# A change to a kernel

A Trainium2 kernel in raw Bass. Each change is traced through the code before it is run; then its result is given, and at the end why.

## The inputs

From the reference program:

~~~python
D_MODEL = 1024
BATCH = 1
SEQ = 512
DEPTH = 2
GRID_W = 64
CTX_LEN = 256
HEAD_DIM = 64
N_MIXERS = 4
GROUP_HEADS = D_MODEL // (N_MIXERS * HEAD_DIM)
GROUP_WIDTH = GROUP_HEADS * HEAD_DIM
KV_HEADS = GROUP_HEADS // 2
KV_WIDTH = KV_HEADS * HEAD_DIM
Q_BLOCK = 128
WINDOW = 128
ROPE_THETA = 10000.0
GLA_DK = HEAD_DIM // 2
GLA_KW = GROUP_HEADS * GLA_DK
GLA_GATE_RANK = 16
GLA_GATE_TAU = 16.0
GLA_CHUNK = 64
MLSTM_CHUNK = 64
D_FF = 4 * D_MODEL
N_MOD = 6
EPS = 1e-6
NEG = -1e30
IN_SPLITS = (GROUP_WIDTH, KV_WIDTH, KV_WIDTH,
             GROUP_WIDTH, KV_WIDTH, KV_WIDTH,
             GLA_KW, GLA_KW, GROUP_WIDTH, GROUP_WIDTH, 2 * GLA_GATE_RANK,
             GROUP_WIDTH, GROUP_WIDTH, GROUP_WIDTH, GROUP_WIDTH,
             2 * GROUP_HEADS, 2 * GROUP_HEADS)
IN_WIDTH = sum(IN_SPLITS)
kernel_name = 'hybrid_parallel_heads_dit_block'
_drawn_inputs = setup_inputs
def setup_inputs(seed: int = 0) -> dict:
    key = jax.random.key(seed)
    ks = jax.random.split(key, 24)
    f32 = jnp.float32
    nrm = lambda k, shape, s: jax.random.normal(k, shape, f32) * s
    D = D_MODEL
    return {
        'x': nrm(ks[0], (BATCH, SEQ, D), 1.0),
        'c': nrm(ks[1], (BATCH, D), 1.0),
        'ctx': nrm(ks[2], (BATCH, CTX_LEN, D), 1.0),
        'c_ctx': nrm(ks[3], (D,), 1.0),
        'w_mod': nrm(ks[4], (DEPTH, D, N_MOD * D), 0.5 * D ** -0.5),
        'b_mod': nrm(ks[5], (DEPTH, N_MOD * D), 0.02),
        'g_norm1': 1.0 + nrm(ks[6], (DEPTH, D), 0.02),
        'g_norm2': 1.0 + nrm(ks[7], (DEPTH, D), 0.02),
        'w_in': nrm(ks[8], (DEPTH, D, IN_WIDTH), D ** -0.5),
        'g_q_a': 1.0 + nrm(ks[9], (DEPTH, HEAD_DIM), 0.02),
        'g_k_a': 1.0 + nrm(ks[10], (DEPTH, HEAD_DIM), 0.02),
        'g_q_b': 1.0 + nrm(ks[11], (DEPTH, HEAD_DIM), 0.02),
        'g_k_b': 1.0 + nrm(ks[12], (DEPTH, HEAD_DIM), 0.02),
        'sink_b': nrm(ks[13], (DEPTH, GROUP_HEADS), 0.5),
        'w_gla_gate': nrm(ks[14], (DEPTH, 2, GLA_GATE_RANK, GLA_KW), GLA_GATE_RANK ** -0.5),
        'b_gla_gate': nrm(ks[15], (DEPTH, 2, GLA_KW), 0.1),
        'g_gla_out': 1.0 + nrm(ks[16], (DEPTH, HEAD_DIM), 0.02),
        'b_mlstm_i': nrm(ks[17], (DEPTH, 2, GROUP_HEADS), 0.1),
        'b_mlstm_f': 3.0 + nrm(ks[18], (DEPTH, 2, GROUP_HEADS), 0.5),
        'g_mlstm_out': 1.0 + nrm(ks[19], (DEPTH, HEAD_DIM), 0.02),
        'w_out': nrm(ks[20], (DEPTH, D, D), D ** -0.5),
        'w_mlp1': nrm(ks[21], (DEPTH, D, D_FF), D ** -0.5),
        'w_mlp2': nrm(ks[22], (DEPTH, D_FF, D), D_FF ** -0.5),
    }
def setup_inputs(seed=0):
    import zlib
    import numpy as np
    out = dict(_drawn_inputs(seed))
    spreads = {}
    factors = {'g_norm1': 6.718,
     'g_norm2': 4.381,
     'g_q_a': 8.0,
     'g_k_a': 8.0,
     'g_q_b': 8.0,
     'g_k_b': 8.0,
     'sink_b': 8.0,
     'b_gla_gate': 8.0,
     'g_gla_out': 8.0,
     'b_mlstm_i': 64.0,
     'g_mlstm_out': 64.0}
    for name, (base, spread) in spreads.items():
        noise = np.random.default_rng([zlib.crc32(name.encode()), seed]).standard_normal(out[name].shape)
        drawn = base * np.exp(spread * noise) if base else spread * noise
        out[name] = __import__('jax').numpy.asarray(drawn.astype(out[name].dtype))
    for name, factor in factors.items():
        out[name] = (out[name] * factor).astype(out[name].dtype)
    return out
~~~

## The kernel

This version passes the check below. Parts that the changes do not touch are left out, as marked.

~~~python
import numpy as np
import concourse.bass as bass
from concourse import mybir
F32 = mybir.dt.float32
F32R = mybir.dt.float32r
BF16 = mybir.dt.bfloat16
U8 = mybir.dt.uint8
ALU = mybir.AluOpType
ACT = mybir.ActivationFunctionType
AX_X = mybir.AxisListType.X
P = 128
D_MODEL = 1024
SEQ = 512
CTX = 256
T = SEQ + CTX
DEPTH = 2
GRID_W = 64
HD = 64
KD = D_MODEL // P
TILES = T // P
LAT_TILES = SEQ // P
GLA_DK = 32
GATE_RANK = 16
GLA_TAU = 16.0
# ... lines 25 to 30 left out
IN_SLOTS = 12
OUT_SLOTS = D_MODEL // WC
QUARTERS = 4
BLOCKS = 4
PROJ = IN_SLOTS + OUT_SLOTS
# ... lines 36 to 38 left out
FEATS = 13
# ... lines 40 to 69 left out
ORDER = ((4, 5, 0, 1, 2, 3), (5, 4, 3, 2, 1, 0))
LEVELS = (64, 32, 16, 8, 4, 2, 1)
C_IDENT, C_BLOCK, C_SWAP = 0, P, 2 * P
C_COS = 3 * P
# ... lines 74 to 80 stand in the diff
C_ALL = C_RIGHT + P
V_C = 0
# ... lines 83 to 95 left out
    def add(self, k=1):
        self.n += k
        return self.at(0)
# ... lines 99 to 109 left out
def build(nc, x_in, ctx_in, w_big, w_mod, vecs, consts, gla_gate, rows, out):
    def place(name, off, shape, dt=F32):
        return nc.alloc_sbuf_tensor_at(name, [P] + list(shape), dt, offset=off)
    base = (nc.sbuf_base + 63) // 64 * 64
    cur = [base]
    def keep(name, shape, dt=F32):
        size = int(np.prod(shape)) * {F32: 4, F32R: 4, BF16: 2, U8: 1}[dt]
        off = cur[0]
        cur[0] += (size + 31) // 32 * 32
        return place(name, off, shape, dt)
    RX = cur[0]
# ... lines 121 to 126 left out
    cst = keep("cst", [C_KEEP])
    ones = keep("ones", [1])
    lmask = keep("lmask", [8, P], U8)
    ident_b = keep("ident_b", [P], BF16)
    m_left = keep("m_left", [P], BF16)
# ... lines 132 to 137 stand in the diff
    modt = [modall[:, l * 2 * 48:(l + 1) * 2 * 48] for l in range(DEPTH)]
    gs = keep("gs", [KD, 2])
    mod_acc_at = cur[0]
    mod_part = keep("mod_part", [WC])
    csw = keep("csw", [KD, 32])
    wg = keep("wg", [2, P])
# ... lines 144 to 156 left out
    dcb = keep("dcb", [4, TILES])
    col = keep("col", [TILES, 2, 4, 4])
    ident = cst[:, C_IDENT:C_IDENT + P]
    block = cst[:, C_BLOCK:C_BLOCK + P]
    swap = cst[:, C_SWAP:C_SWAP + P]
    cos = cst[:, C_COS:C_COS + SEQ]
    sin = cst[:, C_SIN:C_SIN + SEQ]
# ... lines 164 to 169 stand in the diff
    RU = RS + KD * TB
    RV = RU + 16 * TB
    END = RV + 6 * 260 * 4 + 6 * 256 * 4 + 6 * 512 * 4
    assert END <= nc.sbuf_usable_end, (END, nc.sbuf_usable_end)
    h_hi = place("h_hi", RH, [KD, T], F32R)
    h_lo = place("h_lo", RS, [KD, T], F32R)
# ... lines 176 to 189 left out
    ft = [None] * FEATS
    v_ab = place("v_ab", RU + 6 * TB, [TILES, 256])
    for i in range(6):
        ft[i] = place(f"ft{i}", RU + i * TB, [T])
    for i in range(6, FEATS):
        ft[i] = place(f"ft{i}", RU + (i + 2) * TB, [T])
    SPARE = RU + 15 * TB
    vd1 = place("vd1", RV, [TILES, 4, 65])
# ... lines 198 to 238 left out
    st = [place(f"st{i}", RX + 5 * TB + i * 2048, [SEQ]) for i in range(2)]
# ... lines 240 to 247 left out
    r1 = place("r1", RU + 4 * TB, [T])
    r2 = place("r2", RU + 5 * TB, [T])
    lsf = place("lsf", SPARE, [T])
    bb = [place(f"bb{d}", RU + (6 + d) * TB, [T]) for d in range(2)]
    eqk = [place(f"eqk{b}", RV + 6 * 516 * 4 + b * 2 * TB, [2, T]) for b in range(2)]
# ... lines 253 to 259 stand in the diff
    o += 8192
    vw = place("vw", o, [2, 4, 65])
    o += 2080
    t1 = place("t1", o, [2, 4, 65])
    t2 = place("t2", o + 2080, [2, 4, 65])
    hh = place("hh", o + 4160, [2, 4, 64])
    cst_d = place("cst_d", o + 6208, [2, 2, 2, 65])
    dd = place("dd", o + 8288, [2, 4])
    rd = place("rd", o + 8320, [2, 4])
# ... lines 269 to 272 left out
    ps = nc.alloc_psum_tensor("ps", [P, 4096], F32)
# ... lines 274 to 280 left out
    def bank(b, a=0, n=512):
        return ps[:, b * 512 + a:b * 512 + a + n]
    def heads_of(nt):
        return ps[:, 2048:4096].rearrange("p (h c) -> p h c", h=4)[:, :, 0:nt * P]
    def pair(g, a=0, n=1024):
        return bank(2 * (g % 2), a, n)
    S = {}
    def sem(name):
        if name not in S:
            S[name] = nc.alloc_semaphore(name)
        return S[name]
    def tile_landed(name):
        return sem(f"tile_landed{('11', '12', '21', '22').index(name)}")
    def cols(j, n=1):
        return slice(j * P, (j + n) * P)
    def bc(ap, n):
        return ap.unsqueeze(2).to_broadcast([ap.shape[0], ap.shape[1], n])
# ... lines 298 to 332 left out
    def key_span(m, j):
# ... lines 334 to 341 left out
        if j > 0:
            masks.append((m_left, lo))
# ... lines 344 to 349 stand in the diff
        return sem("w_landed"), 16 * (w + 1)
    def slot_done(w):
        l = min(w // PROJ, 1)
        s_ = w - PROJ * l
        return l * (2 * PROJ - 1 + 2 * PHASES * QUARTERS) + 2 * (s_ + 1) - (1 if s_ >= 1 else 0)
# ... lines 355 to 381 left out
    def n_q(l):
        return T if l < DEPTH - 1 else SEQ
# ... lines 384 to 405 left out
    with blk:
# ... lines 407 to 497 left out
                        sp.wait_ge(sem("big_done"), big1(q_before, P_before, 1))
# ... lines 499 to 503 left out
                    sp.wait_ge(sem("big_done"), slot_done(w0 + IN_SLOTS))
# ... lines 505 to 540 left out
                sp.wait_ge(sem("big_done"), slot_done(w0 + IN_SLOTS))
# ... lines 542 to 572 left out
                        sp.wait_ge(sem("big_done"), bigs.at(2 * op_user_before(P_) + 2 + 2 * PHASES * ahead))
# ... lines 574 to 656 left out
        def _(gp):
# ... lines 658 to 669 left out
            def T_(name):
                return c.setdefault(name, Tally())
            def gla_step(l, q):
# ... lines 673 to 689 left out
                elif 0 <= x < 12:
                    li = (x - 1) // 2 + 2
                    if li >= 3:
                        gp.wait_ge(sem("lev_done"), 16 * l + 2 * (li - 1))
# ... lines 694 to 701 left out
            def finish_c(l):
                nj = n_q(l) // P
                yc = y_c[:, 0:nj, :]
                gp.wait_ge(sem("yc_ready"), TILES * l + nj)
                gp.wait_ge(sem("oc_done"), TILES * l + nj)
                nc.gpsimd.tensor_tensor(sq_c[:, 0:nj, :], yc, yc, ALU.mult).then_inc(sem("sqc_ready"), 1)
                gp.wait_ge(sem("gate_ready"), 2 * l + 1)
                gp.wait_ge(sem("sqc_ready"), 2 * l + 1)
                nc.gpsimd.tensor_tensor(yc, yc, ro[:, 0:nj, 0:256], ALU.mult).then_inc(sem("sqc_ready"), 1)
                gp.wait_ge(sem("sqc_ready"), 2 * (l + 1))
# ... lines 712 to 717 stand in the diff
                    gp.wait_ge(sem("y_hi"), 8 * l + k + 1)
                    nc.gpsimd.tensor_tensor(yT_lo[:, k, 0:n], yT_ab[:, k, 0:n], yT_hi[:, k, 0:n].bitcast(F32),
                                            ALU.subtract).then_inc(sem("yab_lo"), 1)
            for l in range(DEPTH):
                if l == 1:
                    low(l * PROJ + 1, 0)
                    gp.wait_ge(sem("h_ready"), KD + 6)
# ... lines 725 to 730 stand in the diff
        def _(act):
            big = Tally()
            w_n = Tally()
            c = {}
            def T_(name):
                return c.setdefault(name, Tally())
            def split_hi(w, i=None):
# ... lines 738 to 740 left out
                if i is not None:
                    act.wait_ge(land, i * 64 + n)
                    act.wait_ge(sem("big_done"), i * 16 + slot_done(w - 2))
                else:
                    act.wait_ge(land, n)
                    if PROJ <= w < PROJ + 2:
                        act.wait_ge(sem("big_done"), slot_done(PROJ - 1) + 2 * PHASES * QUARTERS - 2 * (PROJ + 1 - w))
                    elif w >= 2:
                        act.wait_ge(sem("big_done"), slot_done(w - 2))
                nc.scalar.activation(w_hi[w % 2][:], raw[0][:], ACT.Copy).then_inc(sem("hi_ready"), 1)
            stage_n = [0]
            def stage_end():
                act.drain().then_inc(sem("stage_done"), 1)
                stage_n[0] += 3
                act.wait_ge(sem("stage_done"), stage_n[0])
            own = Tally()
            def step(ins):
                ins.then_inc(sem("act_step"), 1)
                act.wait_ge(sem("act_step"), own.add())
# ... lines 760 to 762 left out
            nc.scalar.activation(cs[:, :, 1], vcol[0][:, V_CC:V_CC + KD], ACT.Exp,
                                 scale=-1.0).then_inc(sem("c_exp"), 1)
# ... lines 765 to 783 left out
            def norm_mlp(l, n_t, high_w):
# ... lines 785 to 788 left out
                for th in range(2):
                    at = slice(th * h, (th + 1) * h)
                    step(nc.scalar.activation(tmp[3][:, at], bank(4, th * h, h), ACT.Ln, bias=eps[:, 0:1],
                                              scale=1.0 / D_MODEL))
                    nc.scalar.activation(tmp[3][:, at], tmp[3][:, at], ACT.Exp,
                                         scale=-0.5).then_inc(sem("rstd_ready"), 1)
# ... lines 795 to 898 left out
                    act.wait_ge(sem("r_raw"), l + 1)
# ... lines 900 to 971 left out
            def in_proj(l):
                scale = {6: GLA_DK ** -0.5, 10: HD ** -0.5, 11: HD ** -0.5}
                pending = None
                for s in range(IN_SLOTS):
                    for m in range(2):
# ... lines 977 to 986 left out
                        if (s, m) in FEAT_OF:
                            f, g = FEAT_OF[s, m], group_of(s, m)
                            n = n_q(l) if f in Q_FEATS else T
                            act.wait_ge(sem("big_done"), big.at(0))
# ... lines 991 to 993 left out
                            else:
                                ins = nc.scalar.activation(ft[f][:, 0:n], pair(g, 0, n), ACT.Copy,
                                                           scale=scale.get(f, 1.0))
# ... lines 997 to 1000 left out
            def attention(l):
# ... lines 1002 to 1005 left out
                act.wait_ge(sem("big_done"), big.at(0))
# ... lines 1007 to 1014 left out
                def evac(u):
# ... lines 1016 to 1027 left out
                    nc.scalar.activation(probT[u % 2][:, 8:8 + n_lat, :], bank(6, 0, n_lat * P).rearrange(
                        "p (k t) -> p k t", t=P), ACT.Copy).then_inc(sem("eb_ready"), 1)
                for u, (m, j, p) in enumerate(pairs):
# ... lines 1031 to 1043 left out
                    if u == GATE_U + 2:
                        act.wait_ge(sem("msc_ready"), l + 1)
                        rsqrt_mean(ms_c[:, 0:n_q(l) // P * 4]).then_inc(sem("rstdc_ready"), 1)
                evac(n - 1)
                T_("nba").add(n), T_("nbb").add(n), T_("trc").add(n), T_("pv").add(n)
# ... lines 1049 to 1076 stand in the diff
                def high(k, src, ready):
                    act.wait_ge(*ready)
                    nc.scalar.activation(yT_hi[:, k, 0:n], src, ACT.Copy).then_inc(sem("y_hi"), 1)
                stage = (sem("stage_done"), stage_n[0])
# ... lines 1081 to 1100 left out
                    act.wait_ge(sem("big_done"), big1(q, P_ - 2, c_ if P_ < A_PHASES else 1))
                elif q > 0:
                    act.wait_ge(sem("big_done"), big1(q - 1, A_PHASES + B_SLOTS - 2 + P_, 1))
                else:
                    act.wait_ge(sem("big_done"), slot_done(2 * PROJ - 2 + P_))
# ... lines 1106 to 1109 left out
                        act.wait_ge(sem("big_done"), big1(0, P_ - 3, 1))
# ... lines 1111 to 1123 left out
                        act.wait_ge(sem("big_done"), big1(q, P_, c_))
# ... lines 1125 to 1127 left out
                        act.wait_ge(sem("big_done"), big1(q, P_, c_))
# ... lines 1129 to 1159 left out
                act.wait_ge(sem("big_done"), big.at(2 * (P_ - 2) + c_ + 1))
                nc.scalar.activation(chunk(w_hi[r], c_), src, ACT.Copy).then_inc(sem("mw_hi"), 1)
            def mlp_quarter(l, n_t, first, last, norm_next=False):
# ... lines 1163 to 1166 left out
                    act.wait_ge(sem("big_done"), big.at(2 * u + 2))
# ... lines 1168 to 1188 left out
                        act.wait_ge(sem("big_done"), big.at(2 * P_ + c_ + 1))
# ... lines 1190 to 1192 left out
                            act.wait_ge(sem("big_done"), big.at(2 * P_ + c_ + 1))
# ... lines 1194 to 1225 left out
                if norm_next:
                    split_hi(PROJ)
                    square_x(13, 0)
                    rstd(slice(HALF, T), bank(5, 0, HALF))
# ... lines 1230 to 1236 stand in the diff
                if l == 0:
                    T_("acc").add(TILES)
                    split_hi(0)
                norm(l, 1, T, x_total)
# ... lines 1241 to 1248 left out
                for s in range(OUT_SLOTS):
# ... lines 1250 to 1252 left out
                    elif s == 2 and l == 0:
                        act.wait_ge(sem("big_done"), slot_done(w0 + IN_SLOTS + 2))
# ... lines 1255 to 1295 left out
        def _(dve):
            c = {}
            def T_(name):
                return c.setdefault(name, Tally())
            big = Tally()
            own = Tally()
            def step(ins):
                ins.then_inc(sem("dve_step"), 1)
                dve.wait_ge(sem("dve_step"), own.add())
            stage_n = [0]
            def stage_end():
                dve.drain().then_inc(sem("stage_done"), 1)
                stage_n[0] += 3
                dve.wait_ge(sem("stage_done"), stage_n[0])
# ... lines 1310 to 1324 left out
            def make_masks():
                dve.wait_ge(sem("masks_landed"), 16)
# ... lines 1327 to 1332 stand in the diff
                v.tensor_scalar(p_before[:], cload[:, C_RIGHT - C_KEEP:C_RIGHT - C_KEEP + P], BIG, None, ALU.mult)
            mod_n = Tally()
            sum_n = Tally()
            def mod_out(s, i=None, src=bank(6, 0, 4)):
# ... lines 1337 to 1345 left out
                v.tensor_tensor(a.rearrange("p (m c) -> p m c", c=2), src.rearrange("p (m c) -> p m c", c=2),
                                bc(b, 2), ALU.add).then_inc(sem("mod_out"), 1)
# ... lines 1348 to 1440 left out
            def in_proj(l):
                pending = None
                for s in range(IN_SLOTS):
                    for m in range(2):
# ... lines 1445 to 1458 left out
                                tokens(l, s, m)
# ... lines 1460 to 1466 stand in the diff
                j0, n = token_tiles(l, s, m)
                src = pair(g, 0, n * 256).rearrange("p (j c) -> p j c", j=n)
                if s == VAB_SLOT:
                    dve.wait_ge(sem("qe_ready"), 2 * (l + 1))
                    dst = v_ab[:, j0:j0 + n, :]
# ... lines 1472 to 1479 left out
            def gla_step(l, q):
# ... lines 1481 to 1495 left out
                elif q == 13:
# ... lines 1497 to 1499 left out
                    for d in range(2):
                        v.tensor_copy(dex[:, d, :], ends[d])
                        last = v.tensor_tensor(ex[:, d, :].rearrange("p (j t) -> p j t", t=P), bc(ends[d], P),
# ... lines 1503 to 1525 left out
                elif 0 <= x < 16:
# ... lines 1527 to 1533 left out
                    if x == 3:
                        dve.wait_ge(sem("snap_ready"), 5 * (l + 1))
                        st = snap[:].rearrange("p d j (h c) -> p (d j) h c", c=64)
# ... lines 1537 to 1614 left out
            def mlstm_gates(l, part):
                gates = ft[12]
# ... lines 1617 to 1628 left out
                elif part == 1:
# ... lines 1630 to 1634 left out
                    for j in range(TILES):
                        f0, f1 = gates[64:68, cols(j)], gates[96:100, cols(j)][:, ::-1]
                        v.tensor_tensor_scan(f0, one, f0, 0.0, ALU.mult, ALU.add)
                        last = v.tensor_tensor_scan(f1, one1, f1, 0.0, ALU.mult, ALU.add)
                    step(last)
                elif part in (2, 3):
                    if part == 2:
                        step(v.tensor_tensor(r1[R, :], gates[R, :], gates[F, :], ALU.subtract))
                    for s in range(TILES // 2 * (part - 2), TILES // 2 * (part - 1)):
                        for d in range(2):
# ... lines 1645 to 1649 left out
                            last = v.tensor_tensor_scan(m_, a_, a_, mp[r, j:j + 1], ALU.max, ALU.max)
                        step(last)
                        if s < TILES - 1:
                            for d in range(2):
# ... lines 1654 to 1657 left out
                                last = v.tensor_tensor(mp[r, jn:jn + 1], gates[f, e:e + 1], gates[r, e:e + 1], ALU.add)
                            step(last)
                if part == 3:
                    v.tensor_copy(mend[0:4, :], tt(gates[0:4, :])[:, :, P - 1])
                    step(v.tensor_copy(mend[32:36, :], tt(gates[32:36, :])[:, :, 0]))
                    v.tensor_tensor(tt(r1[64:100, :]), tt(r1[R, :]), bc(mend[R, :], P), ALU.subtract)
# ... lines 1664 to 1669 stand in the diff
                step(v.tensor_copy(gqk[:, 1:4:2], g4[:, 1:4:2]))
                v.tensor_scalar(nsink[:], rowc[:, 0:4], -1.0, None, ALU.mult)
            def turned(l, i):
                if i == 0:
                    dve.wait_ge(sem("oc_done"), TILES * l + n_q(l) // P)
# ... lines 1675 to 1680 left out
                v.tensor_tensor(rt[i % 3][:], rt[i % 3][:], st[i % 2][:], ALU.add).then_inc(sem("turned"), 1)
# ... lines 1682 to 1691 left out
            def attention(l):
# ... lines 1693 to 1736 left out
                for u in range(n + 2):
# ... lines 1738 to 1749 left out
                    if u == GATE_U:
                        nj = n_q(l) // P
                        dve.wait_ge(sem("sqc_ready"), 2 * l + 1)
                        v.tensor_reduce(ms_c[:, 0:nj * 4], sq_c[:, 0:nj, :].rearrange("p j (h c) -> p (j h) c", c=64),
                                        AX_X, ALU.add).then_inc(sem("msc_ready"), 1)
                    if u == GATE_U + 2:
                        dve.wait_ge(sem("sigmoid_ready"), 3 * (l + 1))
# ... lines 1757 to 1807 stand in the diff
                            v.tensor_tensor(dst, dst, hh[:, d], ALU.add).then_inc(sem("yd_ready"), 1)
                        else:
# ... lines 1810 to 1816 stand in the diff
                yd = y_d[:, 0:nj, :]
                def low(k):
                    dve.wait_ge(sem("y_hi"), 8 * l + k + 1)
                    v.tensor_tensor(yT_lo[:, k, 0:n], bank(4 + 2 * (k % 2), 0, n),
                                    yT_hi[:, k, 0:n].bitcast(F32), ALU.subtract).then_inc(sem("y_lo"), 1)
# ... lines 1822 to 1827 left out
                yd = yd.rearrange("p j (h c) -> p (j h) c", c=64)
                v.tensor_tensor(yd, yd, bc(ms_d[:, 0:nj * 4], 64), ALU.mult).then_inc(sem("d_ready"), 1)
                for k in range(4, 8):
                    low(k)
            def residual(l, n_t, k, ga):
                mt = modt[l][:].rearrange("p (m c) -> p m c", c=2)
                dve.wait_ge(sem("big_done"), big.add())
# ... lines 1835 to 1892 left out
                        dve.wait_ge(sem("big_done"), big1(0, P_ - 3, 1))
# ... lines 1894 to 1913 left out
                    dve.wait_ge(sem("big_done"), big1(q, 0, 0))
# ... lines 1915 to 1934 left out
                    dve.wait_ge(sem("big_done"), big1(q, P_, c_))
# ... lines 1936 to 1943 left out
                    dve.wait_ge(sem("big_done"), big1(q, A_PHASES + g // 2, g % 2))
# ... lines 1945 to 2005 left out
                    dve.wait_ge(sem("big_done"), big.at(2 * u + 2))
# ... lines 2007 to 2056 left out
                    dve.wait_ge(sem("big_done"), big.at(2 * P_ + c_ + 1))
# ... lines 2058 to 2074 left out
                    dve.wait_ge(sem("big_done"), big.at(PHASES * part + 2 + c_ + 1))
# ... lines 2076 to 2252 left out
        def _(pe):
            c = {}
            def T_(name):
                return c.setdefault(name, Tally())
# ... lines 2257 to 2259 left out
                pe.drain().then_inc(sem("stage_done"), 1)
                stage_n[0] += 3
                pe.wait_ge(sem("stage_done"), stage_n[0])
# ... lines 2263 to 2327 left out
                            ins.then_inc(sem("big_done"), 1)
# ... lines 2329 to 2338 left out
                        ins.then_inc(sem("big_done"), 1)
# ... lines 2340 to 2502 left out
                            ins.then_inc(sem("big_done"), 1)
# ... lines 2504 to 2592 left out
                T_("exp").add(2 * n), T_("yab").add(n // 2), T_("ec").add(n)
            def mlstm(l):
# ... lines 2595 to 2655 stand in the diff
                    pe.wait_ge(sem("y_lo"), 4 * l + k - 5)
                at = 4 + 2 * (k % 2)
                for j in range(n_q(l) // P):
# ... lines 2659 to 2683 left out
                                    ins.then_inc(sem("big_done"), 1)
# ... lines 2685 to 2741 left out
                        ins.then_inc(sem("big_done"), 1)
# ... lines 2743 to 2755 left out
                        ins.then_inc(sem("big_done"), 1)
# ... lines 2757 to 2815 left out
                    ins.then_inc(sem("big_done"), 1)
# ... lines 2817 to 2894 left out
def _in_columns():
# ... lines 2896 to 2904 left out
    gates = -np.ones(P, dtype=np.int64)
# ... lines 2906 to 2917 left out
def _constants():
# ... lines 2919 to 2931 left out
    col = (t % GRID_W).astype(np.float32)
    ang = np.concatenate([row[:, None] * inv, col[:, None] * inv], axis=-1).astype(np.float32)
    idx = (p % HD) // 2
    c[:, C_COS:C_COS + SEQ] = np.cos(ang).T[idx]
    c[:, C_SIN:C_SIN + SEQ] = np.sin(ang).T[idx]
    for d in range(2):
# ... lines 2938 to 2945 stand in the diff
        same = (s_ // (2 * h)) == (t_ // (2 * h))
        c[:, C_LEVEL + (i + 1) * P:C_LEVEL + (i + 2) * P] = same & ((s_ // h) != (t_ // h))
# ... lines 2948 to 2989 left out
~~~

## The check

Each version is built for the chip and then run in the instruction-level simulator with its race detector on. The run must end, and the outputs must be finite and agree with the reference within bounds. A version can fail by a data race, a semaphore race, a deadlock, NaN or inf, wrong values, a read of memory that it has not written, or a refusal by the build. The simulator fills memory that was never written with NaN and refuses most reads of bytes that still belong to an earlier tile.

## Change 1, to the kernel above

~~~diff
--- before.py
+++ after.py
@@ -74,7 +74,8 @@
 C_SIN = C_COS + SEQ
 C_SEL = C_SIN + SEQ
 C_HM = C_SEL + 8
-C_KEEP = C_HM + 8
+C_GROUP = C_HM + 8
+C_KEEP = C_GROUP + 2
 C_LEVEL = C_KEEP
 C_LEFT = C_LEVEL + 8 * P
 C_RIGHT = C_LEFT + P
@@ -132,6 +133,7 @@
     m_right = keep("m_right", [P], BF16)
     p_after = keep("p_after", [P], BF16)
     p_before = keep("p_before", [P], BF16)
+    of_group = keep("of_group", [2], F32R)
     vcol = [keep("vcol0", [V_ALL]), keep("vcol1", [LV1])]
     cs = keep("cs", [KD, 2])
     modall = keep("modall", [DEPTH * 2 * 48])
@@ -164,6 +166,7 @@
     sel = cst[:, C_SEL:C_SEL + 8]
     hm8 = cst[:, C_HM:C_HM + 4]
     row2 = cst[:, C_HM + 4:C_HM + 6]
+    row4 = cst[:, C_HM + 4:C_HM + 8]
     TB = T * 4
     RH = cur[0]
     RS = RH + KD * TB
@@ -253,7 +256,8 @@
     sacc = place("sacc", RX, [4, T])
     snap = place("snap", RX + 4 * TB, [2, TILES, 256])
     qe = [ft[6], ft[7]]
-    qdb = place("qdb", RS, [4, T])
+    row_parts = place("row_parts", RU + 14 * TB, [T], F32R)
+    spread = [place("spread0", RH + 6 * TB, [3, 4, P], F32R), place("spread1", RU + 8 * TB, [3, 4, P], F32R)]
     ktd = place("ktd", RS + 4 * TB, [TILES, 256])
     o = RU
     wb = [place(f"wb{b}", o + b * 4096, [2, 4, P]) for b in range(2)]
@@ -344,6 +348,18 @@
         if j < LAT_TILES - 1:
             masks.append((m_right, 512 - P))
         return lo, list(range(k0, k1 + 1)) + [4, 5], masks
+    def reads(l, s):
+        return l == 0 or ORDER[0][s] < LAT_TILES
+    def out_n(l, s, d):
+        return 2 * TILES * l + 2 * (s - 2 * l) + d + 1
+    def inter_n(l, s, d):
+        return 2 * (TILES - 1) * l + 2 * (s - 1 - l) + d + 1
+    def step_n(l, s, d):
+        return 2 * (TILES - 1) * l + 2 * s + d + 1
+    def qk_of(d):
+        return ps[:, 2 * 512:4 * 512].rearrange("p (f a b t) -> p a b f t", f=2, a=2, b=2)[:, d]
+    def inflow_d(d):
+        return bank(4 + d, 260, 130).rearrange("p (b c) -> p b c", b=2)
     MLP_1 = 2 * PROJ
     N_W = MLP_1
     def landed(w):
@@ -712,6 +728,25 @@
                 gp.wait_ge(sem("rstdc_ready"), l + 1)
                 yc = yc.rearrange("p j (h c) -> p (j h) c", c=64)
                 nc.gpsimd.tensor_tensor(yc, yc, bc(ms_c[:, 0:nj * 4], 64), ALU.mult).then_inc(sem("c_ready"), 1)
+            def spread_rows(l):
+                gp.wait_ge(sem("rows_split"), l + 1)
+                gp.wait_ge(sem("big_done"), slot_done(l * PROJ + IN_SLOTS - 1))
+                for j in range(n_q(l) // P):
+                    if j == 3:
+                        gp.wait_ge(sem("msc_ready"), l + 1)
+                    ins = nc.gpsimd.tensor_tensor(spread[j // 3][:, j % 3], row_parts[:, cols(j)].bitcast(F32).unsqueeze(1)
+                                                  .to_broadcast([P, 4, P]), bc(row4, P), ALU.mult)
+                ins.then_inc(sem("spread_ready"), 1)
+            def weigh_values(l):
+                gp.wait_ge(sem("stage_done"), 3 * (2 * l + 1))
+                gp.wait_ge(sem("vd_ones"), l + 1)
+                for s in range(TILES - 1):
+                    for d in range(2):
+                        j = ORDER[d][s]
+                        if s >= 1:
+                            gp.wait_ge(sem("ud_done"), step_n(l, s - 1, d))
+                        nc.gpsimd.tensor_tensor(vw[:, d], vd1[:, j], bc(col[:, j, 0, 2 + d, :], 65),
+                                                ALU.mult).then_inc(sem("vw_ready"), 1)
             def low_ab(l):
                 n = n_q(l)
                 for k in range(4):
@@ -725,6 +760,8 @@
                 low(l * PROJ + 2, 1)
                 in_proj(l)
                 finish_c(l)
+                spread_rows(l)
+                weigh_values(l)
                 low_ab(l)
                 lows(l * PROJ + IN_SLOTS + 2, (l + 1) * PROJ)
         @blk.scalar
@@ -1049,28 +1086,35 @@
             def mlstm(l):
                 for a, n in ((0, 4), (4, 2)):
                     act.wait_ge(sem("kd_done"), T_("kd").add())
-                    nc.scalar.activation(ktd[:, a:a + n, :], pair(a // 4, 0, n * 256).rearrange(
+                    nc.scalar.activation(ktd[:, a:a + n, :], bank(4 + a // 2, 0, n * 256).rearrange(
                         "p (j c) -> p j c", j=n), ACT.Copy).then_inc(sem("ktd_ready"), 1)
-                for p_ in range(2):
-                    for hf in range(2):
-                        rr = slice(64 * hf, 64 * hf + 64)
-                        nc.scalar.activation(qdb[rr, 2 * p_ + hf, 0:n_q(l)], ft[8 + p_][rr, 0:n_q(l)],
-                                             ACT.Copy).then_inc(sem("qdb_ready"), 1)
-                k = 0
-                for s in range(TILES):
+                def decays(s):
                     for d in range(2):
                         j = ORDER[d][s]
-                        if l == DEPTH - 1 and j >= LAT_TILES:
-                            continue
-                        act.wait_ge(sem("mb_done"), T_("mb").add())
-                        if k >= 4:
-                            act.wait_ge(sem("num_done"), T_("num").n + k - 3)
+                        act.wait_ge(sem("mb_done"), out_n(l, s, d))
+                        if s >= 2 and reads(l, s - 2):
+                            act.wait_ge(sem("num_done"), out_n(l, s - 2, d))
                         for h in range(4):
                             ins = nc.scalar.activation(wb[s % 2][:, d, h, :], bank(d, h * P, P), ACT.Exp,
                                                        bias=col[:, j, 0, d, h:h + 1], scale=-1.0)
                         ins.then_inc(sem("w_ready"), 1)
-                        k += 1
-                T_("num").add(k)
+                def weigh_inter(s):
+                    for d in range(2):
+                        j = ORDER[d][s]
+                        act.wait_ge(sem("inter_done"), inter_n(l, s, d))
+                        if reads(l, s - 1):
+                            act.wait_ge(sem("yd_ready"), out_n(l, s - 1, d))
+                        for h in range(4):
+                            ins = nc.scalar.activation(t1[:, d, h, :], bank(6 + h % 2, (2 * d + h // 2) * 65, 65), ACT.Copy,
+                                                       scale=col[:, j, 1, d, h:h + 1])
+                        ins.then_inc(sem("inter_ready"), 1)
+                if reads(l, 0):
+                    decays(0)
+                for s in range(TILES):
+                    if s > 0 and reads(l, s):
+                        weigh_inter(s)
+                    if s + 1 < TILES and reads(l, s + 1):
+                        decays(s + 1)
             def finish(l):
                 n = n_q(l)
                 nj = n // P
@@ -1230,7 +1274,6 @@
                     square_x(13, 1)
                     T_("acc").add(6)
             x_total = 0
-            for l in range(DEPTH):            x_total = 0
             for l in range(DEPTH):
                 n_t = T if l == 0 else SEQ
                 w0 = l * PROJ
@@ -1327,6 +1370,7 @@
                 dve.wait_ge(sem("c_landed"), 48)
                 v.tensor_copy(lmask[:], cload[:, 0:8 * P].rearrange("p (a b) -> p a b", a=8))
                 v.tensor_copy(ident_b[:], ident)
+                v.tensor_copy(of_group[:], cst[:, C_GROUP:C_GROUP + 2])
                 v.tensor_scalar(m_left[:], cload[:, C_LEFT - C_KEEP:C_LEFT - C_KEEP + P], -BIG, None, ALU.mult)
                 v.tensor_scalar(m_right[:], cload[:, C_RIGHT - C_KEEP:C_RIGHT - C_KEEP + P], -BIG, None, ALU.mult)
                 v.tensor_scalar(p_after[:], cload[:, C_LEFT - C_KEEP:C_LEFT - C_KEEP + P], BIG, None, ALU.mult)
@@ -1460,7 +1504,7 @@
                         row_at(l, q)
                         gla_step(l, q + 1)
                         row_at(l, q + 1)
-                v.memset(vd1[:, :, :, 64:65], 1.0)
+                v.memset(vd1[:, :, :, 64:65], 1.0).then_inc(sem("vd_ones"), 1)
             def tokens(l, s, m):
                 g = group_of(s, m)
                 dve.wait_ge(sem("big_done"), big.at(0))
@@ -1664,6 +1708,11 @@
                     v.tensor_tensor(tt(r2[R, :]), bc(mp[R, :], P), tt(gates[R, :]), ALU.subtract)
                     v.scalar_tensor_tensor(r2[64:100, :], gates[F, :], -1.0, gates[R, :], ALU.mult, ALU.subtract)
                     v.tensor_tensor(dec[R, :], mp[R, :], mend[R, :], ALU.subtract).then_inc(sem("r_raw"), 1)
+                    dve.wait_ge(sem("r_raw"), l + 1)
+                    step(v.tensor_copy(row_parts[64:128, :], gates[0:64, :]))
+                    v.tensor_tensor(row_parts[0:64, :], gates[0:64, :], row_parts[64:128, :].bitcast(F32),
+                                    ALU.subtract).then_inc(sem("rows_split"), 1)
+                    dve.wait_ge(sem("rows_split"), l + 1)
             def gains(l):
                 g4 = lvec(l, LV_GQK, 4)
                 v.tensor_scalar(gqk[:, 0:4:2], g4[:, 0:4:2], HD ** -0.5, None, ALU.mult)
@@ -1757,51 +1806,47 @@
                         gate_gain(l, 1)
                 T_("sca").add(n), T_("scb").add(n), T_("pv").add(n), T_("exp").add(2 * n), T_("trc").add(n)
             def mlstm(l):
-                for h in range(4):
-                    a = 64 - 64 * (h % 2)
-                    v.memset(qdb[a:a + 64, h, 0:n_q(l)], 0.0)
-                v.memset(cst_d[:], 0.0).then_inc(sem("qdb_zero"), 1)
-                dve.wait_ge(sem("qdb_zero"), l + 1)
                 seen = set()
                 for s in range(TILES):
                     cur_, nxt = s % 2, (s + 1) % 2
+                    if reads(l, s):
+                        for d in range(2):
+                            dve.wait_ge(sem("w_ready"), out_n(l, s, d))
+                            dve.wait_ge(sem("qk_done"), out_n(l, s, d))
+                            w = wb[s % 2][:, d].rearrange("p (b f) t -> p b f t", f=2)
+                            v.tensor_tensor(w, w, qk_of(d), ALU.mult).then_inc(sem("p_ready"), 1)
+                    if s < TILES - 1:
+                        for d in range(2):
+                            j = ORDER[d][s]
+                            dve.wait_ge(sem("ud_done"), step_n(l, s, d))
+                            if s == 0:
+                                last = v.tensor_copy(cst_d[:, d, nxt], inflow_d(d))
+                            else:
+                                dve.wait_ge(sem("state_ready"), step_n(l, s - 1, d))
+                                for p_ in range(2):
+                                    last = v.scalar_tensor_tensor(
+                                        cst_d[:, d, nxt, p_, :], cst_d[:, d, cur_, p_, :], dcb[:, 2 * d + p_, j:j + 1],
+                                        inflow_d(d)[:, p_], ALU.mult, ALU.add)
+                            last.then_inc(sem("state_ready"), 1)
+                    if not reads(l, s):
+                        continue
+                    for d in range(2):
+                        dve.wait_ge(sem("num_done"), out_n(l, s, d))
+                        intra = bank(4 + d, 0, 260).rearrange("p (h c) -> p h c", h=4)
+                        if s == 0:
+                            last = v.tensor_copy(t2[:, d], intra)
+                        else:
+                            dve.wait_ge(sem("inter_ready"), inter_n(l, s, d))
+                            last = v.tensor_tensor(t2[:, d], t1[:, d], intra, ALU.add)
+                    step(last)
+                    j0, j1 = ORDER[0][s], ORDER[1][s]
+                    a, b = 8 * j0 + 6, 8 * j1 + 7
+                    floor = col[:].rearrange("p j x y h -> p (j x y) h")[:, a:b + (1 if b > a else -1):b - a, :]
+                    step(v.scalar_tensor_tensor(dd[:], t2[:, :, :, 64], -1.0, t2[:, :, :, 64], ALU.mult, ALU.max))
+                    step(v.tensor_tensor(dd[:], dd[:], floor, ALU.max))
+                    step(v.reciprocal(rd[:], dd[:]))
                     for d in range(2):
                         j = ORDER[d][s]
-                        if s < TILES - 1:
-                            if s >= 1:
-                                dve.wait_ge(sem("ud_done"), T_("udv").add())
-                            v.tensor_tensor(vw[:, d], vd1[:, j], bc(col[:, j, 0, 2 + d, :], 65),
-                                            ALU.mult).then_inc(sem("vw_ready"), 1)
-                    if s == TILES - 1:
-                        T_("udv").add(2)
-                    outs = [d for d in range(2) if not (l == DEPTH - 1 and ORDER[d][s] >= LAT_TILES)]
-                    for d in outs:
-                        dve.wait_ge(sem("w_ready"), T_("w").add())
-                        dve.wait_ge(sem("qk_done"), T_("qkd").add())
-                        v.tensor_tensor(wb[s % 2][:, d], wb[s % 2][:, d],
-                                        bank(2 + d).rearrange("p (h t) -> p h t", h=4),
-                                        ALU.mult).then_inc(sem("p_ready"), 1)
-                    for d in range(2):
-                        j = ORDER[d][s]
-                        if s < TILES - 1:
-                            dve.wait_ge(sem("ud_done"), T_("ud").add())
-                            for p_ in range(2):
-                                last = v.scalar_tensor_tensor(
-                                    cst_d[:, d, nxt, p_, :], cst_d[:, d, cur_, p_, :], dcb[:, 2 * d + p_, j:j + 1],
-                                    bank(d, p_ * 65, 65), ALU.mult, ALU.add)
-                            last.then_inc(sem("state_ready"), 1)
-                            dve.wait_ge(sem("state_ready"), T_("st").add())
-                    for d in outs:
-                        j = ORDER[d][s]
-                        dve.wait_ge(sem("num_done"), T_("num").add())
-                        inter = bank(6 + d, 0, 260).rearrange("p (h c) -> p h c", h=4)
-                        intra = bank(4 + d, 0, 260).rearrange("p (h c) -> p h c", h=4)
-                        step(v.tensor_tensor(t1[:, d], inter, bc(col[:, j, 1, d, :], 65), ALU.mult))
-                        step(v.tensor_tensor(t2[:, d], t1[:, d], intra, ALU.add))
-                        step(v.scalar_tensor_tensor(dd[:, d, :], t2[:, d, :, 64], -1.0, t2[:, d, :, 64],
-                                                    ALU.mult, ALU.max))
-                        step(v.tensor_tensor(dd[:, d, :], dd[:, d, :], col[:, j, 1, 2 + d, :], ALU.max))
-                        step(v.reciprocal(rd[:, d, :], dd[:, d, :]))
                         dst = y_d[:, j, :].rearrange("p (h c) -> p h c", h=4)
                         if j in seen:
                             step(v.tensor_tensor(hh[:, d], t2[:, d, :, 0:64], bc(rd[:, d, :], 64), ALU.mult))
@@ -1810,7 +1855,7 @@
                             seen.add(j)
                             v.tensor_tensor(dst, t2[:, d, :, 0:64], bc(rd[:, d, :], 64),
                                             ALU.mult).then_inc(sem("yd_ready"), 1)
-                        dve.wait_ge(sem("yd_ready"), T_("yd").add())
+                    dve.wait_ge(sem("yd_ready"), out_n(l, s, 1))
             def finish(l):
                 n = n_q(l)
                 nj = n // P
@@ -2595,61 +2640,79 @@
                 for a, n in ((0, 4), (4, 2)):
                     for j in range(a, a + n):
                         for p_ in range(2):
-                            ins = nc.tensor.transpose(pair(a // 4, (j - a) * 256 + p_ * P, P),
+                            ins = nc.tensor.transpose(bank(4 + j // 2, j % 2 * 256 + p_ * P, P),
                                                       ft[10 + p_][:, cols(j)], ident)
                     ins.then_inc(sem("kd_done"), 1)
-                pe.wait_ge(sem("ktd_ready"), T_("ktd").add(2))
-                pe.wait_ge(sem("qdb_ready"), T_("qdb").add(4))
-                pe.wait_ge(sem("qdb_zero"), l + 1)
-                st0 = T_("st").n
-                for s in range(TILES):
-                    cur_ = s % 2
-                    outs = [d for d in range(2) if not (l == DEPTH - 1 and ORDER[d][s] >= LAT_TILES)]
-                    if s >= 1:
-                        pe.wait_ge(sem("state_ready"), st0 + 2 * s)
-                    for d in outs:
+                def rows_out(s):
+                    for d in range(2):
                         j = ORDER[d][s]
                         mk = (p_after, p_before)[d]
+                        if s >= 1 and reads(l, s - 1):
+                            pe.wait_ge(sem("w_ready"), out_n(l, s - 1, d))
                         mm(bank(d), ident_b[:], mk[:].unsqueeze(1).to_broadcast([P, 4, P]), start=True, stop=False)
+                        mm(bank(d), of_group[:, d:d + 1].to_broadcast([P, P]), spread[j // 3][:, j % 3],
+                           start=False, stop=True).then_inc(sem("mb_done"), 1)
+                def query_key(s):
+                    for d in range(2):
+                        j = ORDER[d][s]
+                        if s >= 1 and reads(l, s - 1):
+                            pe.wait_ge(sem("p_ready"), out_n(l, s - 1, d))
+                        for p_ in range(2):
+                            for hf in range(2):
+                                r = slice(64 * hf, 64 * hf + 64)
+                                ins = mm(bank(2 + hf, (2 * d + p_) * P, P), ft[10 + p_][r, cols(j)],
+                                         ft[8 + p_][r, cols(j)], start=True, stop=True)
+                        ins.then_inc(sem("qk_done"), 1)
+                def inflow(s):
+                    for d in range(2):
+                        j = ORDER[d][s]
+                        pe.wait_ge(sem("vw_ready"), step_n(l, s, d))
+                        if s >= 1:
+                            pe.wait_ge(sem("state_ready"), step_n(l, s - 1, d))
                         for h in range(4):
-                            ins = mm(bank(d, h * P, P), sel[:, 4 * d + h:4 * d + h + 1].to_broadcast([P, P]),
-                                     ft[12][:, cols(j)], start=False, stop=(h == 3))
-                        ins.then_inc(sem("mb_done"), 1)
-                        if T_("pk").n >= 1:
-                            pe.wait_ge(sem("p_ready"), T_("pr").n)
+                            hf = h % 2
+                            a = (4 + d) * 512 + 260 + (h // 2) * 65
+                            ins = mm(ps[64 * hf:64 * hf + 64, a:a + 65], ktd[:, j, h * 64:h * 64 + 64],
+                                     vw[:, d, h, :], start=True, stop=True)
+                        ins.then_inc(sem("ud_done"), 1)
+                def inter(s):
+                    for d in range(2):
+                        j = ORDER[d][s]
+                        pe.wait_ge(sem("state_ready"), step_n(l, s - 1, d))
+                        if s > 1 and reads(l, s - 1):
+                            pe.wait_ge(sem("inter_ready"), inter_n(l, s - 1, d))
                         for p_ in range(2):
-                            ins = mm(bank(2 + d, p_ * 256, 256), ft[10 + p_][:, cols(j)],
-                                     qdb[:, 2 * p_:2 * p_ + 2, cols(j)], start=True, stop=True)
-                        ins.then_inc(sem("qk_done"), 1)
-                    if s < TILES - 1:
-                        for d in range(2):
-                            j = ORDER[d][s]
-                            pe.wait_ge(sem("vw_ready"), T_("vw").add())
-                            if d in outs:
-                                pe.wait_ge(sem("w_ready"), T_("w").add())
-                            for h in range(4):
-                                hf = h % 2
-                                a = d * 512 + (h // 2) * 65
-                                ins = mm(ps[64 * hf:64 * hf + 64, a:a + 65], ktd[:, j, h * 64:h * 64 + 64],
-                                         vw[:, d, h, :], start=True, stop=True)
-                            ins.then_inc(sem("ud_done"), 1)
-                    else:
-                        T_("w").add(len(outs))
-                    for d in outs:
+                            for hf in range(2):
+                                r = slice(64 * hf, 64 * hf + 64)
+                                ins = mm(bank(6 + hf, (2 * d + p_) * 65, 65), ft[8 + p_][r, cols(j)],
+                                         cst_d[r, d, s % 2, p_, :], start=True, stop=True)
+                        ins.then_inc(sem("inter_done"), 1)
+                def intra(s):
+                    for d in range(2):
                         j = ORDER[d][s]
-                        pe.wait_ge(sem("p_ready"), T_("pr").add())
-                        if T_("ydn").n >= 2:
-                            pe.wait_ge(sem("yd_ready"), T_("ydn").n - 1)
-                        T_("ydn").add()
-                        T_("pk").add()
-                        for h in range(4):
-                            mm(bank(6 + d, h * 65, 65), qdb[:, h, cols(j)], cst_d[:, d, cur_, h // 2, :],
-                               start=True, stop=True)
+                        pe.wait_ge(sem("p_ready"), out_n(l, s, d))
+                        if s >= 1 and reads(l, s - 1):
+                            pe.wait_ge(sem("yd_ready"), out_n(l, s - 1, d))
                         for h in range(4):
                             ins = mm(bank(4 + d, h * 65, 65), wb[s % 2][:, d, h, :], vd1[:, j, h, :],
                                      start=True, stop=True)
                         ins.then_inc(sem("num_done"), 1)
-                T_("st").add(2 * (TILES - 1))
+                pe.wait_ge(sem("spread_ready"), l + 1)
+                if reads(l, 0):
+                    rows_out(0)
+                    query_key(0)
+                pe.wait_ge(sem("ktd_ready"), 2 * (l + 1))
+                for s in range(TILES):
+                    if s < TILES - 1:
+                        inflow(s)
+                    if s > 0 and reads(l, s):
+                        inter(s)
+                    if s + 1 < TILES and reads(l, s + 1):
+                        rows_out(s + 1)
+                    if reads(l, s):
+                        intra(s)
+                    if s + 1 < TILES and reads(l, s + 1):
+                        query_key(s + 1)
             def turn_out(l, k, y, ready):
                 pe.wait_ge(*ready)
                 if k >= 6:
@@ -2938,8 +3001,10 @@
         for h in range(4):
             c[32 * d + h, C_SEL + 4 * d + h] = 1.0
             c[32 * h:32 * h + 32, C_HM + h] = 1.0
-    for i in range(2):
+    for i in range(4):
         c[:, C_HM + 4 + i] = p % 32 == i
+    for d in range(2):
+        c[:, C_GROUP + d] = p // 32 % 2 == d
     s_, t_ = p[:, None], p[None, :]
     c[:, C_LEVEL:C_LEVEL + P] = np.eye(P)
     for i, h in enumerate(LEVELS):
~~~

### Trace

1. Hunks in order.
- Constants: C_GROUP (2 columns), so C_KEEP grows by 2.
- Buffers: of_group (8 B per partition, F32R), row4, row_parts at RU+14*TB, spread0 at RH+6*TB and spread1 at RU+8*TB. qdb goes.
- Helpers: reads, out_n, inter_n, step_n, qk_of (banks 2,3), inflow_d (bank 4+d, columns 260..389).
- Pool queue: spread_rows and weigh_values, with spread_ready and vw_ready.
- ACT: ktd is read from banks 4 to 6. decays and weigh_inter (banks 6,7 into t1) are new, and a duplicate loop header goes.
- DVE: of_group, vd_ones, row_parts, and mlstm rewritten.
- PE: rows_out, query_key, inflow, inter, intra.
- Host: row selectors for i=2,3 and C_GROUP.

2. Who writes of_group and row4? `v.tensor_copy(of_group[:], cst[:, C_GROUP:C_GROUP + 2])` follows c_landed. Host columns C_HM+4..7 are p%32==i, and C_GROUP+d is p//32%2==d. Partitions 32d..32d+31 and 64+32d..95+32d form group d. The old sel picked partition 32d+h, which is the same row. The removed header only reset x_total, so the loop below it still runs twice.

3. Does row_parts overlap live data? TB is 3072. ft[12] is RU+(12+2)*TB, so row_parts is ft[12] itself. The first copy reads gates[0:64] and overwrites partitions 64..127, the F rows. Their readers include the r1, mp and r2 instructions, and `dve.wait_ge(sem("r_raw"), l + 1)` stands between. The second write replaces 0..63 by gates minus the rounded part, after step() has completed the copy. High part plus low part gives back the row. The unused rows stay finite, since the old sel matmul already multiplied all 128 partitions by zeros.
The subtract has inputs starting at partitions 0 and 64. The passing r1 instruction has gates[R] and gates[F], whose quadrants also differ, so this check accepts the form. For the hang that the Trainium skill gives under "VectorE: DVE Perf Modes", the following wait on rows_split ends the exposure.

4. spread. Each buffer takes 3*4*128*4 = 6144 B = 2*TB. spread0 covers h_hi k=6,7, and `gp.wait_ge(sem("big_done"), slot_done(l * PROJ + IN_SLOTS - 1))` puts it after the last input projection. spread1 covers ft[6], ft[7], the qe buffers. j=3 waits for msc_ready, and finish_c has by then seen yc_ready. Layer 0 writes j=0..5. Layer 1 writes j=0..3, and only j<4 is read. Lines that place other buffers there are left out. The lower mLSTM buffers end at RU+8192+2080+8352 = RU+18624, below RU+24576.

5. Counts. Layer 0: out_n runs 1..12, inter_n 1..10, step_n 1..10. Layer 1 reads from s=2: ORDER gives 4,5 and 5,4 first in the two directions. out_n(1,2,0)=13, inter_n(1,2,0)=11, step_n(1,0,0)=11. The last values are 20, 18 and 20. Each increments once per direction, so no gap shows.

6. Can it deadlock? Layer 0, s=0: PE has issued rows_out(0), query_key(0), inflow(0), then rows_out(1) needs w_ready(0). ACT decays(0) has only mb_done to meet. intra(0) needs p_ready(0), and query_key(1) the same. s=1: inflow(1) needs state_ready(0), which DVE gives after ud_done(0). inter(1) feeds weigh_inter(1), which waits yd_ready(0); that needs num_done(0). s=5: inter(5) and intra(5) remain, with no inflow. In layer 1, rows_out(2) is issued at s=1 with no predecessor wait. No cycle.

7. Are the zeroings of qdb and cst_d missed? query_key uses 64-row slices, so no zero half is needed. At s=0 the state is `v.tensor_copy(cst_d[:, d, nxt], inflow_d(d))`, and no inter runs, so nothing unwritten is read. State s writes cst_d slot (s+1)%2, last read by inter(s-1). That precedes inflow(s) on PE, and matmuls complete in program order; ud_done(s) closes it.

8. floor slice: s=0 gives a=38, b=47, step 9, picking 38 and 47. s=1 gives a=46, b=39, step -7, stop 38, picking 46 and 39. s=5 gives 30 and 7. These are col[j,1,2+d]. The shape [P,2,4] fits dd.

9. wb slots: decays(2) waits num_done(0,d). vw: the Pool queue waits ud_done(s-1,d). t1: weigh_inter waits yd_ready(s-1,d). rows_out(s+1) waits w_ready(s,d) for bank d. All byte reuse is held. The stage_end call sites behind the Pool queue's wait 3*(2l+1) are left out.

10. Row tiles: query_key sends rows 0..63 to bank 2 and rows 64..127 to bank 3; inter sends them to 6 and 7. Different row tiles thus never share a bank within a direction. qk_of orders f=bank, a=d, b=p_, so head 2*p_+hf lands correctly.

11. Do engines share a bank while unordered? The Trainium skill's "PSUM — Partial Sum Buffer" makes the unit bank × quadrant, disjoint columns included. Take s=1. DVE forms p_ready(1,0), p_ready(1,1), then reads `inflow_d(d)[:, p_]`, bank 4 columns 260..389. PE intra(1,0) writes `bank(4 + d, h * 65, 65)`, bank 4 columns 0..259. Its waits are p_ready(1,0) and yd_ready(0,0), both met before the DVE read ends. It has no wait on state_ready(1,0). The DVE read waits only for ud_done(1,0) and state_ready(0,0), neither of which covers intra(1,0). The pair is unordered on one bank and all partitions. At s=0 the same pair exists.

12. Further cases. query_key(s) direction 1 writes banks 2 and 3 while DVE may read qk_of(0): direction 0 asks only for qk_done(s,0). inter(s) direction 1 writes banks 6 and 7 while ACT reads direction 0 after inter_done(s,0). inflow(s+1) may write bank 4 while DVE adds intra(s) from it. The replaced code kept bank 2+d, 4+d and 6+d per direction, with num_done after both writes.

13. Forecast: byte order, counts and arithmetic hold as far as printed. The fault expected first is the PSUM bank conflict of steps 11 and 12. The bytes are disjoint, so a detector that judges by bytes alone would let it through, which leaves a large chance of passing. By the bank rule, it is a race.

Verdict before the run: it fails with a data race (chance of passing: 46 in 100).

### Result

The version failed with a data race.

~~~text
PsumBankConflict: PSUM bank conflict (core 0): DVE READ(ps) and the earlier PE WRITE(ps) both use PSUM bank 2, partitions 0-31, and nothing orders them: the earlier instruction is PE instruction #2423 and engine DVE is only synchronized with PE instructions through #2420.
Prior Instruction I-9995 :  PE Matmult out=[dt.float32@ps_set+1408:[[4096, 128], [1, 128]]] in=[dt.float32@ft9_134_set+640:[[768, 64], [1, 128]], dt.float32@ft11_136_set+640:[[768, 64], [1, 128]]] start_tensor_calc=True stop_tensor_calc=True tile_size=(64, 128) tile_position=(0, 0) 
Current Instruction I-4525 : DVE TensorTensor wait:S[qk_done]>=1 out=[dt.float32@wb0_212_set:[[1024, 128], [1, 512]]] in=[dt.float32@wb0_212_set:[[1024, 128], [1, 512]], dt.float32@ps_set+1024:[[4096, 128], [128, 2], [512, 2], [1, 128]]] op=AluOpType.mult  update:S[p_ready]++1
~~~

## Trying a fix

Step 12 found this fault. PE instruction #2423 is a direction 1 matmul of `query_key(0)`: ps offset 1408 is bank 2, column 384. The DVE product waits for `qk_done` >= 1, direction 0, so PE is known only through #2420. Steps 11 and 12 name the same slip on banks 4 to 7.

~~~diff
--- before.py
+++ after.py
@@ -1102,5 +1102,5 @@
                     for d in range(2):
                         j = ORDER[d][s]
-                        act.wait_ge(sem("inter_done"), inter_n(l, s, d))
+                        act.wait_ge(sem("inter_done"), inter_n(l, s, 1))
                         if reads(l, s - 1):
                             act.wait_ge(sem("yd_ready"), out_n(l, s - 1, d))
@@ -1813,5 +1813,5 @@
                         for d in range(2):
                             dve.wait_ge(sem("w_ready"), out_n(l, s, d))
-                            dve.wait_ge(sem("qk_done"), out_n(l, s, d))
+                            dve.wait_ge(sem("qk_done"), out_n(l, s, 1))
                             w = wb[s % 2][:, d].rearrange("p (b f) t -> p b f t", f=2)
                             v.tensor_tensor(w, w, qk_of(d), ALU.mult).then_inc(sem("p_ready"), 1)
@@ -2668,4 +2668,6 @@
                         j = ORDER[d][s]
                         pe.wait_ge(sem("vw_ready"), step_n(l, s, d))
+                        if s >= 1 and reads(l, s - 1):
+                            pe.wait_ge(sem("yd_ready"), out_n(l, s - 1, 0))
                         if s >= 1:
                             pe.wait_ge(sem("state_ready"), step_n(l, s - 1, d))
@@ -2681,5 +2683,5 @@
                         pe.wait_ge(sem("state_ready"), step_n(l, s - 1, d))
                         if s > 1 and reads(l, s - 1):
-                            pe.wait_ge(sem("inter_ready"), inter_n(l, s - 1, d))
+                            pe.wait_ge(sem("inter_ready"), inter_n(l, s - 1, 1))
                         for p_ in range(2):
                             for hf in range(2):
@@ -2692,4 +2694,6 @@
                         j = ORDER[d][s]
                         pe.wait_ge(sem("p_ready"), out_n(l, s, d))
+                        if s < TILES - 1:
+                            pe.wait_ge(sem("state_ready"), step_n(l, s, d))
                         if s >= 1 and reads(l, s - 1):
                             pe.wait_ge(sem("yd_ready"), out_n(l, s - 1, d))
~~~

Readers of banks 2, 3, 6 and 7 now wait for both directions, and `inter` waits for both earlier reads. `query_key(s + 1)` follows `intra(s)`, which has waited for both products. `intra` waits for the state read and `inflow` for `yd_ready`, which follows the `t2` reads. Every new wait needs only earlier PE work, so no cycle appears. The main risk is a second fault in row_parts, spread or left-out lines, which the stopped run hid. Chance of passing: 75 in 100.

The patched version passed the check.

The run confirms that the build, the race detector and the value check accept the patched version; it was not run on a chip. The patch cures the fault and keeps the change's layout. It gives up overlap: direction 0's reads wait for direction 1's matmuls. `inflow` waits for `yd_ready`, which comes after the reciprocal, though the read of `intra` into `t2` ends earlier. No hunk was tested alone.

## Why change 1 failed

The rule is bank × 32-partition quadrant, disjoint columns included, as the Trainium skill's page "PSUM — Partial Sum Buffer" gives it. The replaced code kept the directions apart with `bank(2 + d)`, so a count of the reader's own direction was enough.

On a chip an overlap in time raises `PSUM_COLLISION` and can return wrong data, disjoint columns included, by the same page. This version was not run on one.

The trace in hindsight. Step 12 decided it with its first pair, on banks 2 and 3. The pair worked out at length, in step 11, is a second fault under the same bank rule, but within one direction: the state read and `intra` of direction d share bank 4+d. The patched version orders it: `intra` waits for `state_ready` at `step_n(l, s, d)`. It also orders step 12's other pairs. The result settles the doubt in step 13 whether the detector judges by bytes alone: it names the bank and partitions 0-31. Steps 4 and 9 leave other buffers and the stage ends to left-out lines, and the passing run met no fault there. The failing run reports its first conflict only, so step 11's pair has no message of its own.

To carry over. When a change repacks PSUM so that two products share a bank, of two loop directions or of one, check each engine's read of one product against the matmuls of the other by bank and quadrant, even where columns are disjoint. A wait count that covers only the product being read is too small unless something else orders the other product's matmuls against the read.
